# A change to a kernel

A Trainium2 kernel in raw Bass. Each change is traced through the code before it is run; then its result is given, and at the end why.

## The inputs

From the reference program:

~~~python
D_MODEL = 1024
BATCH = 1
SEQ = 256
DEPTH = 1
ATT_HEAD_DIM = 128
ATT_HEADS = 8
ATT_WIDTH = ATT_HEADS * ATT_HEAD_DIM
MOBA_BLOCK = 256
MOBA_TOPK = 3
MOBA_QCHUNK = 64
REL_BUCKETS = 32
REL_MAX_DIST = 2048
MLSTM_HEADS = 4
MLSTM_WIDTH = D_MODEL
MLSTM_HEAD_DIM = MLSTM_WIDTH // MLSTM_HEADS
MLSTM_CHUNK = 64
QKV_BLOCK = 4
CONV_WIDTH = 4
MIX_WIDTH = ATT_WIDTH + MLSTM_WIDTH
IN_COLS = 4 * ATT_WIDTH + 2 * MLSTM_WIDTH
RMS_EPS = 1e-6
LN_EPS = 1e-5
_first_inputs = first_inputs
_narrow_inputs = first_inputs
CHUNK = 64
Q_BLOCK = 128
HEAD_DIM = 64
N_DIFF_HEADS = 4
N_SB_HEADS = 8
DIFF_WIDTH = N_DIFF_HEADS * 2 * HEAD_DIM
SB_WIDTH = N_SB_HEADS * HEAD_DIM
MIX_WIDTH_2 = DIFF_WIDTH + SB_WIDTH
IN_WIDTH = 3 * MIX_WIDTH_2
D_FF = 4 * D_MODEL
ROPE_THETA = 10000.0
NORM_EPS = 1e-6
N_MOD = 6
DEPTH_3 = 2
MEM_LEN = 256
MEM_HEADS = 4
MEM_WIDTH = MEM_HEADS * HEAD_DIM
MIX_WIDTH_3 = D_MODEL
CONV_CH = MIX_WIDTH_3 - MEM_WIDTH
CONV_WIDTH_3 = 31
SWA_Q_HEADS = 12
WINDOW = 128
def setup_inputs(seed=0):
    out = dict(first_inputs(seed))
    for name, value in second_inputs(seed + 1).items():
        if name != "x":
            out[name + "_2"] = value
    for name, value in third_inputs(seed + 2).items():
        if name != "x":
            out[name + "_3"] = value
    return out
def setup_inputs(seed=0):
    import zlib
    import numpy as np
    out = dict(_drawn_inputs(seed))
    spreads = {}
    factors = {'mix_norm_g_2': 6.391,
     'lambda_q1_2': 3.499,
     'lambda_k1_2': 3.386,
     'lambda_k2_2': 3.326,
     'diff_subln_g_2': 3.196,
     'ffn_norm_g_2': 3.861,
     'mem_norm_g_3': 2.861,
     'mem_k_norm_g_3': 4.863,
     'cv_memq_norm_g_3': 5.591,
     'sw_k_norm_g_3': 2.979,
     'sw_memq_norm_g_3': 6.935}
    for name, (base, spread) in spreads.items():
        noise = np.random.default_rng([zlib.crc32(name.encode()), seed]).standard_normal(out[name].shape)
        drawn = base * np.exp(spread * noise) if base else spread * noise
        out[name] = jnp.asarray(drawn.astype(out[name].dtype))
    for name, factor in factors.items():
        out[name] = (out[name] * factor).astype(out[name].dtype)
    return out
~~~

## The kernel

This version passes the check below. Parts that the changes do not touch are left out, as marked.

~~~python
from contextlib import ExitStack
import numpy as np
import concourse.bass as bass
from concourse import mybir
F32 = mybir.dt.float32
F32R = mybir.dt.float32r
I32 = mybir.dt.int32
ALU = mybir.AluOpType
ACT = mybir.ActivationFunctionType
AX = mybir.AxisListType.X
P = 128
S = 256
NT = S // P
D = 1024
KC = D // P
# ... lines 16 to 49 left out
SPLIT_SLOTS = 3
# ... lines 51 to 109 left out
    at, out, n = {}, [], 0
    parts = {k: parts[k] for k in EARLY + tuple(k for k in parts if k not in EARLY)}
    for k, a in parts.items():
        at[k] = (n, n + a.shape[1])
# ... lines 114 to 139 left out
    def sig(self, name, *key, by=1):
        self.n[name] = self.n.get(name, 0) + by
        self.seen[(name,) + key] = self.n[name]
        return Signal(name, self.sem(name), self.value(name, self.n[name]), self.n[name])
    def at(self, name, *key):
        v = self.known.seen[(name,) + key] if self.known else 1
        return self.sem(name), self.value(name, v)
# ... lines 147 to 149 left out
class Jobs:
# ... lines 151 to 154 left out
    def bank(self, *key):
        return self.number(*key) % 4
    def fill(self, pe, *key):
        n = self.n
        self.seen[key] = n
        self.n += 1
        if n >= 4:
            name = f"drained{n % 4}"
            pe.wait_ge(self.c.sem(name), self.c.value(name, n // 4))
        return n % 4
# ... lines 165 to 169 left out
    def full(self, *key):
        n = self.number(*key)
        name = f"filled{n % 4}"
        return self.c.sem(name), self.c.value(name, n // 4 + 1)
    def free(self, *key):
        n = self.number(*key)
        name = f"drained{n % 4}"
        self.c.n[name] = max(self.c.n.get(name, 0), n // 4 + 1)
        return Signal(name, self.c.sem(name), self.c.value(name, n // 4 + 1), n // 4 + 1)
    def emptied(self, *key):
        n = self.number(*key)
        name = f"drained{n % 4}"
        return self.c.sem(name), self.c.value(name, n // 4 + 1)
# ... lines 183 to 186 left out
    def free(self, key, signal):
        n = self.number[key]
        self.freed[n] = (signal.name, signal.base)
    def half_free(self, hp, signal):
        self.halves[hp] = (signal.name, signal.base)
    def half_wait(self, hp, ahead=0):
# ... lines 193 to 214 left out
def program(nc, A, out, const_at, known=None, upto=9):
    c = Count(known[0] if known else None)
    J = Jobs(c, known[1] if known else None)
    W = Stream(c, known[2] if known else None)
    ctx = ExitStack()
    with ctx:
# ... lines 221 to 232 left out
        ident, ones = C("ident"), C("ones")
# ... lines 234 to 264 left out
        xtr = sb("xtr", 8, 8)
# ... lines 266 to 292 left out
        with ExitStack() as phase:
            def se(name, *shape, dt=F32):
                return phase.enter_context(nc.sbuf_tensor(name, [P, *shape], dt))
            w_hi, w_lo = se("w_hi", SPLITS, PIECE // 2, dt=F32R), se("w_lo", SPLITS, PIECE // 2, dt=F32R)
            with ExitStack() as inner:
# ... lines 298 to 304 stand in the diff
                return phase.enter_context(nc.sbuf_tensor(name, [P, *shape], dt))
            x_hi, x_lo = sm("x_hi", MSLOTS, PIECE // 2), sm("x_lo", MSLOTS, PIECE // 2)
            act_hi, act_lo = sm("act_hi", 8, P), sm("act_lo", 8, P)
            hg_hi, hg_lo = sm("hg_hi", KC, P), sm("hg_lo", KC, P)
            ey_hi, ey_lo, ey = sm("ey_hi", D), sm("ey_lo", D), sm("ey", D, dt=F32)
# ... lines 310 to 312 left out
        ps = [ctx.enter_context(nc.psum_tensor(f"bank{i}", [P, 512], F32)) for i in range(4)]
        acc = [ctx.enter_context(nc.psum_tensor(f"sum{i}", [P, 512], F32)) for i in range(4)]
# ... lines 315 to 318 left out
        def U(unit, *dims, off=0):
            n = int(np.prod(dims))
            v = arena[:, unit * 1024 + off:unit * 1024 + off + n]
            return v.rearrange("p (a b) -> p a b", a=dims[0]) if len(dims) == 2 else v
# ... lines 323 to 325 left out
        mix1 = U(2, 16, S)
# ... lines 327 to 331 left out
        relbias = U(6, HEADS1, 384)
        qT, kT, vt = U(12, 8, S), U(0, 8, S), U(10, NT, D)
        xmT, xcT, vm = U(12, 8, S), U(2, 8, S), U(10, NT, D)
        qmT, kmT, vmT = U(6, 8, S), U(8, 8, S), logit[:, :, :].rearrange("p a (b n) -> p (a b) n", n=S)
        vrows = [U(15, P, off=P * g) for g in range(4)]
        qraw, kraw = U(12, 2, 512), probT
        qdT, kdT, vd = U(0, 4, S), U(1, 4, S), U(2, NT, 512)
        sqT, skT, sv = U(3, 4, S), U(4, 4, S), U(5, NT, 512)
        mix2 = U(12, 8, S)
        dlogit = U(9, 6, 512)
        gm, gf = U(15, D), U(14, D)
        sz = [U(9, 2, 384), U(11, 2, 384, off=256), U(0, 2, 384)]
        sx = [U(9, 2, 384, off=768), nrm[:, 0, 0:768].rearrange("p (a b) -> p a b", a=2), U(1, 2, 384)]
        sl = [U(10, 2, 384, off=512), nrm[:, 1, 0:768].rearrange("p (a b) -> p a b", a=2), U(2, 2, 384)]
        adasum = [U(14, 512), U(14, 512, off=512), junk[:, 0:512], junk[:, 512:1024]]
        def tile(stage):
            return dlogit if stage in ("d", "dd") else logit
        memkT, memv = U(15, 2, S), U(15, NT, 256, off=512)
        memx, memT = U(12, NT, D), U(12, KC, S)
        uT, cT = U(0, CC, S), U(2, CC, S)
        mqT, mq2 = U(4, 2, S), U(4, 512, off=512)
        sg3 = U(8, 4, 512)
        lnw = U(10, 2, S)
        over_h = dT_hi[:, :, :].rearrange("p (a b) n -> p a (b n)", a=2)
        over_p = probT_r[:, :, :].rearrange("p a b -> p (a b)")
        cv_hi = {0: (d_hi[:, 0, :], d_hi[:, 1, :]), 1: (d_hi[:, 2, :], over_p), 2: (over_h[:, 0, :], over_h[:, 1, :])}
        mix3_hi = [dT_lo[:, k, :] for k in range(CC)]
        mix3_lo = [dT_lo[:, 6 + k, :] for k in range(2)] + [mix3_low[:, k, :] for k in range(4)]
        sq3 = U(5, CC, S)
# ... lines 361 to 366 stand in the diff
        swv = U(3, NT, 256)
        swk_rows = [U(2, 2, S, off=512), U(4, 2, S, off=512)]
        memk_rows = [U(1, 2, S, off=512), U(3, 2, S, off=512)]
        swsq = [U(7, 512), U(7, 512, off=512), U(12, 512), U(12, 512, off=512)]
        rms8 = U(11, 3, S)
        swbias = [U(5, 384, off=384 * h) for h in range(5)] + [U(8, 384, off=384 * h) for h in range(7)]
# ... lines 373 to 407 left out
        def _(sp):
            for t in range(NT):
                sp.dma_start(xres[:, t, :], A["x"].rearrange("a (t p) d -> p (a t) d", p=P)[:, t, :]).then_inc(c.sem(f"x_in{t}"), 16)
            for dst, src in vload[0][1]:
                sp.dma_start(dst, src).then_inc(c.sem("vrows_in0"), 16)
            base = [None]
            def piece(key, *loads):
# ... lines 415 to 428 left out
                for dst, src in loads:
                    sp.dma_start(dst(ring[:, s, :]), src).then_inc(c.sem(f"landed{s}"), 16)
                    W.slot[s] += 16
                W.landing[key] = (s, W.slot[s])
            def shaped(a, b, lo=0, hi=None):
                return lambda slot: slot[:, 0:a * b].rearrange("p (a b) -> p a b", a=a)[:, :, lo:b if hi is None else hi]
            def columns(name, w, col, cols=512):
                v = w.rearrange("(k p) n -> p k n", p=P)
                if cols == 256:
# ... lines 438 to 443 left out
            def ffn(stage, **weights):
                for p, (name, g) in enumerate(FFN[stage]):
                    if len(W.ffn_key(stage, p)) == 2:
                        chunk_rows(name, weights[name], g)
                    else:
                        columns(name, weights[name], 256 * g, 256)
            for i, g in enumerate(B1_ORDER):
# ... lines 451 to 453 left out
                if i == 1:
                    sp.dma_start(consts[:, 2 * P:n_early], A["consts"][:, 2 * P:n_early]).then_inc(c.sem("consts_in"), 16)
                    for x in range(1, 4):
                        for dst, src in vload[x][1]:
                            sp.dma_start(dst, src).then_inc(c.sem(f"vrows_in{x}"), 16)
# ... lines 459 to 469 left out
            if upto >= 2:
# ... lines 471 to 474 left out
                ffn("ff", ff1=A["w_ff1_2"][0], ff2=A["w_ff2_2"][0])
            if upto >= 3:
# ... lines 477 to 483 left out
                ffn("dn", gate=A["cv_w_gate_3"][0], up=A["cv_w_up_3"][0], down=A["cv_w_down_3"][0])
# ... lines 485 to 496 left out
            if upto >= 5:
                base[0], slot0 = W.n, list(W.slot)
                gate, up, down = (A[f"sw_we_{x}_3"].rearrange("a e (k p) n -> (a e) p k n", p=P) for x in ("gate", "up", "down"))
# ... lines 500 to 533 left out
        def _(pe):
# ... lines 535 to 548 left out
            def done(last, *key):
                s = J.filled(*key)
                last.then_inc(s.sem, 1)
                return s
            def free(keys, signal):
                for k in keys:
                    W.free(k, signal)
# ... lines 556 to 566 left out
            def turn_x(stage, idle=(0, 0)):
                banks = [J.fill(pe, stage, q) for q in range(KC // 2)]
# ... lines 569 to 603 left out
            def in_half(hp):
                g, half = hp // 4, hp % 4
                tok, banks = W2_ORDER[g] in (1024, 2560), acc[2 * (g % 2):2 * (g % 2) + 2]
                if half == 0 and g >= 2:
                    pe.wait_ge(*c.at("wide_free", g - 2, 1))
                if g == 0:
                    pe.wait_ge(*c.at("h_split", "mix2", half))
                pe.wait_ge(*c.at("d_lo", hp))
                hi, lo = (w[:, hp % SPLIT_SLOTS, :].rearrange("p (k n) -> p k n", k=2) for w in (d_hi, d_lo))
                for q in range(2):
                    for k in range(2):
                        kk = 2 * half + k
# ... lines 616 to 621 left out
                        else:
                            for j in range(2):
                                x, cols = o[:, j * S:(j + 1) * S], slice(q * S + j * P, q * S + (j + 1) * P)
# ... lines 625 to 689 left out
            banks = [J.fill(pe, "pre", q) for q in range(KC // 2)]
# ... lines 691 to 815 left out
            def b1_out(k):
                first, last_ = k == B1_ORDER_OUT[0], k == B1_ORDER_OUT[-1]
                lo = ring_r[:, W.place(("w_out", k)), :].rearrange("p (k n) -> p k n", k=2)
                for t in range(NT):
                    for h in range(2):
                        for j in range(2):
# ... lines 822 to 825 left out
                            hi, cs = rows_hi[k][j], slice(h * 512, (h + 1) * 512)
# ... lines 827 to 857 left out
            def stick_sums(i):
                pe.wait_ge(*c.at("log1m_ready", i))
                for h in (2 * i, 2 * i + 1):
# ... lines 861 to 863 left out
                    mm(ps[b][:, P:S], ones, l1[:, S:S + P], start=False, stop=True)
# ... lines 865 to 958 left out
            def ffn(stage):
# ... lines 960 to 962 left out
                def used(hp, last, job=None):
                    s = done(last, *job) if job else c.sig("ff_used", stage, hp)
                    if not job:
                        last.then_inc(s.sem, 1)
                    W.halves[stage, hp] = (s.name, s.base)
                n = FFN[stage][-1][1] + 1
                for p, (name, g) in enumerate(FFN[stage]):
                    rows = len(W.ffn_key(stage, p)) == 2
# ... lines 971 to 977 stand in the diff
                                t, h = x // 2, x % 2
                                for half in range(2):
                                    hi, lo = split(2 * p + half)
                                    tok = slice(half * S + t * P, half * S + (t + 1) * P)
                                    for y, (a, w) in enumerate(((f_hi, hi), (f_hi, lo), (f_lo, hi))):
                                        last = mm(acc[x][:, :], a[:, g % 4, tok], w[:, h * 512:(h + 1) * 512],
                                                  start=False, stop=(half == 1 and y == 2))
                                    if x == 3:
                                        used(2 * p + half, last)
# ... lines 987 to 989 left out
                        for half in range(2):
                            hp = 2 * p + half
                            hi, lo = split(hp)
                            for t in range(NT):
                                tok = slice(half * S + t * P, half * S + (t + 1) * P)
                                for x, (a, w) in enumerate(((f_hi, hi), (f_hi, lo), (f_lo, hi))):
                                    for h in range(2):
                                        last = mm(acc[2 * t + h][:, :], a[:, g % 4, tok], w[:, h * 512:(h + 1) * 512],
                                                  start=(g + half + x == 0), stop=False)
                            used(hp, last)
                    else:
                        for half in range(2):
                            hp = 2 * p + half
                            hi, lo = split(hp)
                            hi, lo = (w.rearrange("p (k n) -> p k n", k=4) for w in (hi, lo))
                            for k in range(4):
                                kk = 4 * half + k
                                if p == 0 and stage == "dn":
                                    pe.wait_ge(*c.at("h_split", "cvf", kk))
# ... lines 1009 to 1019 stand in the diff
                pe.wait_ge(*c.at("normed", "mem"))
                turn("mem", nrm)
            turn_x("ffn2", (2, 5))
            keep_busy(4)
            ffn("ff")
# ... lines 1025 to 1035 left out
            def mem_attend(stage, qsrc):
                attend(stage, MEMH, T512,
                       lambda h, t, dst, nk: mm(dst, qsrc[64 * (h % 2):64 * (h % 2) + 64, h // 2, t * P:(t + 1) * P],
# ... lines 1039 to 1091 left out
            for k in range(CC):
                pe.wait_ge(*c.at("cmean_in", k))
                last = mm(ps[b][:, 0:S], ones, cT[:, k, :], start=(k == 0), stop=(k == CC - 1))
# ... lines 1095 to 1098 left out
            for t in range(NT):
# ... lines 1100 to 1103 left out
                if t == 0:
                    b = J.fill(pe, "cvar")
                    for k in range(CC):
                        pe.wait_ge(*c.at("cvar_in", k))
                        var = mm(ps[b][:, 0:S], ones, sq3[:, k, :], start=(k == 0), stop=(k == CC - 1))
# ... lines 1109 to 1112 left out
            for k in range(3):
                lo = ring_r[:, W.place(("cv_out", k)), :].rearrange("p (k n) -> p k n", k=2)
                for t in range(NT):
                    for h in range(2):
                        for j in range(2):
# ... lines 1118 to 1121 left out
                            hi, cs = cv_hi[k][j], slice(h * 512, (h + 1) * 512)
                            mm(acc[2 * t + h][:, :], m_hi, hi[:, cs], start=False, stop=False)
                            mm(acc[2 * t + h][:, :], m_hi, lo[:, j, cs], start=False, stop=False)
                            last = mm(acc[2 * t + h][:, :], m_lo, hi[:, cs], start=False, stop=(k == 2 and j == 1))
# ... lines 1126 to 1132 left out
            ffn("dn")
# ... lines 1134 to 1144 left out
            def rms_rows(g, banks):
# ... lines 1146 to 1236 left out
            banks = [J.fill(pe, "moe", q) for q in range(KC // 2)]
# ... lines 1238 to 1304 left out
            with pe.Fori(0, n_rounds) as r:
# ... lines 1306 to 1315 left out
                def widen(key, weight, g):
                    b = J.fill(pe, key, g)
                    for q in range(4):
                        hp = 2 * ROUND_PIECES.index((weight, g, q // 2)) + q % 2
                        hi, lo = split(hp)
                        if key == "xg" and g == 0 and q % 2 == 0:
                            pe.wait_ge(*c.before("gathered", "next", q // 2))
                        for j in range(2):
                            k = 2 * q + j
                            cols = slice(j * 512, (j + 1) * 512)
# ... lines 1326 to 1334 left out
                def narrow(g):
                    pe.wait_ge(*J.emptied("xt", g))
                    for k in range(4 * g, 4 * g + 4):
                        hp = 2 * ROUND_PIECES.index(("xdown", k // 2)) + k % 2
                        hi, lo = split(hp)
# ... lines 1340 to 1391 left out
        def _(act):
            def do(ins, s=None):
                s = s or c.sig("act_step")
                ins.then_inc(s.sem, 1)
                act.wait_ge(s.sem, s.val)
# ... lines 1397 to 1408 left out
            def copy(dst, key, cols=512, lo=0, rows=slice(0, P), func=ACT.Copy):
                act.wait_ge(*J.full(*key))
                do(f(dst, ps[J.bank(*key)][rows, lo:lo + cols], func), J.free(*key))
# ... lines 1412 to 1423 left out
            def probs_T(stage, h, segs, prev):
                if h >= 2:
                    act.wait_ge(*J.full(prev, h - 2))
                copy(probT[:, h % 2, 0:P * sum(nk for _, _, nk in segs)], (stage + "T", h), P * sum(nk for _, _, nk in segs))
            def head_rms(stage, raws, q0=0):
                for q, raw in enumerate(raws, q0):
                    if q >= 2:
                        act.wait_ge(*J.full(stage, q - 2))
                    do(f(hsq[:, q % 2, :], raw, ACT.Square), c.sig("squares", stage, q))
                    act.wait_ge(*J.full(stage, q))
# ... lines 1434 to 1481 left out
            act.wait_ge(*J.full("mO", MH - 1))
# ... lines 1483 to 1490 left out
            def rows_high(k):
                key, n = ("w_out", k), B1_ORDER_OUT.index(k)
                act.wait_ge(*W.ready(key))
                if n == len(B1_ORDER_OUT) - 2:
                    act.wait_ge(*J.full("b1S", HEADS1 // 2 - 1))
                    act.wait_ge(*J.full("ada", ADA[11]))
                elif n >= 2:
                    if n == len(B1_ORDER_OUT) - 1:
                        act.wait_ge(*J.full("b1S", HEADS1 - 1))
# ... lines 1500 to 1527 left out
            def gains(stage, gain):
                for q in (1, 3):
                    act.wait_ge(*J.full(stage, q))
# ... lines 1531 to 1533 left out
            def high_gains(stage, gain, shift=None, hi=hT_hi):
                def take(q):
                    act.wait_ge(*J.full(stage, q))
                    for j in range(2):
                        k, x = 2 * q + j, hparts[q][:, j * S:(j + 1) * S]
                        b = ps[J.bank(stage, q)][:, j * S:(j + 1) * S]
                        do(f(x, b, ACT.Identity, scale=gain(k), bias=shift(k)) if shift else f(x, b, ACT.Copy, scale=gain(k)),
                           J.free(stage, q) if j else None)
                def high_part(q):
                    act.wait_ge(*J.emptied(stage, q))
                    do(f(pair(hi, q), hparts[q], ACT.Copy), c.sig("h_high", stage, q))
# ... lines 1545 to 1551 left out
            def split_high(upto):
                for hp in range(split_at[0], upto):
# ... lines 1554 to 1559 left out
                    go(f(d_hi[:, hp % SPLIT_SLOTS, :], ring[:, W.place(key), lo:lo + PIECE // 2], ACT.Copy), c.sig("d_hi", hp))
# ... lines 1561 to 1576 left out
            def take_wide(g, *dsts):
                for q, dst in enumerate(dsts):
                    act.wait_ge(*c.at("wide_done", g, q))
                    do(f(dst, acc[2 * (g % 2) + q][:, :], ACT.Copy), c.sig("wide_free", g, q))
            def both(x):
                return x.rearrange("p a b -> p (a b)")
            def softplus(i):
# ... lines 1584 to 1588 left out
                do(f(x, x, ACT.Ln, bias=ones[:, 0:1]), c.sig("softplus", i))
# ... lines 1590 to 1594 left out
            def stick_take(i):
                for h in (2 * i, 2 * i + 1):
                    m = 64 * (h % 2)
                    copy(mix2[m:m + 64, 4 + h // 2, :], ("sbo", h), S, rows=slice(m, m + 64))
# ... lines 1599 to 1647 left out
            act.wait_ge(*J.full("ddO", NDIFF - 1))
            def high_parts(stage):
                at_ = [0]
                def high(upto):
                    for hp in range(at_[0], min(upto, 2 * len(FFN[stage]))):
                        key = W.ffn_key(stage, hp // 2)
                        if hp % 2 == 0:
                            act.wait_ge(*W.ready(key))
                        if hp >= SPLITS:
                            act.wait_ge(*W.ffn_used(stage, hp - SPLITS))
                        lo = (hp % 2) * (PIECE // 2)
# ... lines 1659 to 1677 stand in the diff
            roots("cv", 0, 1)
            copy(pair(memkT, 0), ("memk", 0))
            copy(memv[:, :, :].rearrange("p a b -> p (a b)"), ("memv",))
            gains("cv", lambda k: vec("cv_attn_norm_g_3", k))
# ... lines 1682 to 1687 left out
            def memory(stage):
                for i in range(MEMH + 3):
# ... lines 1690 to 1693 left out
                    if i >= 3:
                        m, h = 64 * ((i - 3) % 2), i - 3
                        copy(mix3[m:m + 64, 6 + h // 2, :], (stage + "O", h), S, rows=slice(m, m + 64))
            def taps(first, end):
                for n in range(first, end):
# ... lines 1699 to 1702 left out
                    go(f(diag[:, n % DIAGS, :], ident, ACT.Copy, scale=col), c.sig("tap_ready", n))
            taps(0, DIAGS)
            copy(pair(mqT, 0), ("cvp", 6))
            head_rms("cvq2", [pair(mqT, 0)], 1)
            def gate(g):
                key = ("cvp", 3 + g)
                act.wait_ge(*J.full(*key))
# ... lines 1710 to 1712 left out
            gate(0)
            cm_exps(0)
            cm_exps(1)
            gate(1)
            copy(probT[:, 0, :], ("cmT", 0))
            copy(probT[:, 1, :], ("cmT", 1))
            cm_exps(2)
            cm_exps(3)
            copy(mix3[:, 6, :], ("cmO", 0), S)
            copy(probT[:, 0, :], ("cmT", 2))
            copy(probT[:, 1, :], ("cmT", 3))
            gate(2)
            copy(mix3[:, 7, :], ("cmO", 1), S)
            def cv_high(k):
                act.wait_ge(*W.ready(("cv_out", k)))
                for j in range(2):
                    go(f(cv_hi[k][j], ring[:, W.place(("cv_out", k)), j * D:(j + 1) * D], ACT.Copy), c.sig("cv_high", k, j))
# ... lines 1730 to 1736 left out
            act.wait_ge(*J.full("cvar"))
            do(f(lnw[:, 1, :], ps[J.bank("cvar")][:, 0:S], ACT.Sqrt, scale=1.0 / CONV, bias=C("eps")[:, 1:2]), J.free("cvar"))
            do(f(sg3[:, 3, 0:1], ones[:, 0:1], ACT.Silu))
            flat = lambda v: v.rearrange("p a b -> p (a b)")
            for k in range(CC):
                act.wait_ge(*c.at("conv_normed", k))
                do(f(mix3[:, k, :], cT[:, k, :], ACT.Silu, scale=vec("cv_ln_g_3", k), bias=vec("cv_ln_b_3", k)),
                   c.sig("conv_act", k))
            high = high_parts("dn")
            high(SPLITS)
            do(f(st[:, 62:63], st[:, 63:64], ACT.Sqrt))
            roots("cvf", 0, 1)
            for q in range(KC // 2):
                act.wait_ge(*J.full("cvf", q))
                for j in range(2):
# ... lines 1752 to 1758 stand in the diff
                act.wait_ge(*J.full(*key))
                x = ps[J.bank(*key)]
                if n == 4:
                    act.wait_ge(*J.full("swr", 0))
                do(f(swsq[n % 4], x[:, :], ACT.Square), c.sig("sw_squares", n))
                for i, (dst, lo, cols, gain) in enumerate(parts):
                    do(f(dst, x[:, lo:lo + cols], ACT.Copy, scale=vec(gain)), J.free(*key) if i == len(parts) - 1 else None)
            def sw_root(g):
                act.wait_ge(*J.full("swr", g))
# ... lines 1768 to 1779 left out
            for i in range(SW_PAIRS + SM_PAIRS + 2):
                if i < SW_PAIRS + SM_PAIRS:
# ... lines 1782 to 1796 left out
                    else:
                        do(f(m[:, 12:13], m[:, 12:13], ACT.Copy), c.sig("pair_exp", i))
                if i == 1:
                    copy(flat(swv), ("swv",))
                if i >= 2:
                    if i >= 4:
                        act.wait_ge(*J.full("aO", i - 4))
                    for h in (2 * i - 4, 2 * i - 3):
                        n = 384 if i - 2 < SW_PAIRS else 512
                        copy(logit[:, h % 4, 0:n], ("aT", h), n)
            if upto < 5:
                return
            for hp in range(AHEAD):
# ... lines 1810 to 1812 left out
                go(f(x_hi[:, hp, :], ring[:, s, lo:lo + PIECE // 2], ACT.Copy), c.sig("hi_ready", "first", hp))
            do(f(aT[:, 510:511], ones[:, 0:1], ACT.Sqrt))
            roots("moe", 0, 1)
            gains("moe", lambda k: vec("sw_ffn_norm_g_3", k))
            copy(aT[0:NEXP, 0:S], ("router",), S, rows=slice(0, NEXP))
            do(f(aT[:, 510:511], ones[:, 0:1], ACT.Exp))
            act.wait_ge(*c.at("router_max"))
            for t in range(NT):
                do(f(rt[:, 2, t, :], rt[:, 0, t, :], ACT.Exp, bias=xtr[:, t, 0:1]), c.sig("exp_done", "router") if t else None)
            for q in range(2):
                act.wait_ge(*J.full("hgfirst", q))
                do(f(flat(hg_hi[:, 4 * q:4 * q + 4, :]), ps[J.bank("hgfirst", q)][:, :], ACT.Copy), c.sig("gather_high", "first", q))
            act.wait_ge(*c.at("rounds_ready"))
            n_rounds = act.value_load(ridi[0:1, 15:16], min_val=NEXP, max_val=NROUND)
            with act.Fori(0, n_rounds) as r:
                c.enter(r)
                at_, next_ = [AHEAD], [0]
                def high(upto):
                    for hp in range(at_[0], upto):
# ... lines 1832 to 1835 left out
                        go(f(x_hi[:, hp % MSLOTS, :], ring[:, s, lo:lo + PIECE // 2], ACT.Copy), c.sig("hi_ready", hp))
                    at_[0] = upto
                def high_next(upto):
                    for hp in range(next_[0], upto):
# ... lines 1840 to 1843 left out
                        go(f(x_hi[:, hp % MSLOTS, :], ring[:, s, lo:lo + PIECE // 2], ACT.Copy), c.sig("hi_ready", hp))
                    next_[0] = upto
                def act_high(g):
                    act.wait_ge(*J.full("xt", g))
                    do(f(flat(act_hi[:, 4 * (g % 2):4 * (g % 2) + 4, :]), ps[J.bank("xt", g)][:, :], ACT.Copy), c.sig("act_high", g))
                do(f(esg[:, 0, 0:1], ones[:, 0:1], ACT.Silu))
                high(6)
# ... lines 1851 to 1853 left out
                for h in range(2):
                    do(f(ey[:, h * 512:(h + 1) * 512], acc[h][:, :], ACT.Copy, scale=gcol[:, 0:1]), c.sig("ey_ready") if h else None)
                for g in range(GROUPS):
                    first = 2 * ROUND_PIECES.index(("xgate", g, 0))
                    high(first + 10)
                    if g >= 2:
                        act.wait_ge(*J.emptied("xu", g - 2))
                    copy(esg[:, g % 2, :], ("xg", g), func=ACT.Silu)
                    if g:
                        act_high(g - 1)
                high(HALVES)
                act_high(GROUPS - 1)
                high_next(AHEAD - 1)
                for q in range(2):
                    act.wait_ge(*J.full("hgnext", q))
                    do(f(flat(hg_hi[:, 4 * q:4 * q + 4, :]), ps[J.bank("hgnext", q)][:, :], ACT.Copy), c.sig("gather_high", "next", q))
# ... lines 1870 to 1873 left out
            for h in range(2):
                act.wait_ge(*(c.at("piece_used", "xdown", FFE // P - 1) if h else c.at("half_summed")))
                do(f(ey_hi[:, h * 512:(h + 1) * 512], acc[h][:, :], ACT.Copy, scale=gcol[:, 0:1]), c.sig("ey_high_end", h))
            c.loop = None
            act.wait_ge(*c.at("mask_turned"))
            do(f(pmT[:, :], acc[2][:, 0:S], ACT.Copy), c.sig("mask_ready"))
        @block.vector
        def _(dve):
            v = nc.vector
            def do(ins, s=None):
                s = s or c.sig("vec_step")
                ins.then_inc(s.sem, 1)
                dve.wait_ge(s.sem, s.val)
# ... lines 1887 to 1890 left out
            def bank(*key):
                dve.wait_ge(*J.full(*key))
                return ps[J.bank(*key)]
# ... lines 1894 to 1897 left out
            def norm(stage, src, dst=nrm, before=lambda t: None):
# ... lines 1899 to 1903 left out
                for t in range(NT):
                    dve.wait_ge(*c.at("rstd", stage, t))
                    do(v.tensor_scalar(dst[:, t, :], src[:, t, :], st[:, s0 + 2 + t:s0 + 3 + t], None, ALU.mult),
                       c.sig("normed", stage) if t else None)
            def gains(stage, gain, shift=None, n=KC, dst=hT, k0=0, every=1):
                for q in range(0, n // 2, every):
                    b = bank(stage, q)
                    for j in range(2):
                        k = 2 * q + j
                        do(v.tensor_scalar(dst[:, k0 + k, :], b[:, j * S:(j + 1) * S], gain(k), shift(k) if shift else None,
# ... lines 1914 to 1919 left out
                    do(v.tensor_scalar(x, b[:, 0:n], scale, None, ALU.mult), J.free(stage + "S", i))
                else:
                    do(v.scalar_tensor_tensor(x, b[:, 0:n], scale, bias, ALU.mult, ALU.add), J.free(stage + "S", i))
# ... lines 1923 to 1943 left out
            def add_sums(stage, into, last, gate=None):
                def add(t, h):
                    dve.wait_ge(*(c.at(*last) if t + h == 2 else c.at("sums", stage, 2 * t + h)))
                    x, a = xres[:, t, h * 512:(h + 1) * 512], acc[2 * t + h][:, :]
                    if gate is not None:
                        do(v.tensor_tensor(junk[:, 0:512], a, gate[:, h * 512:(h + 1) * 512], ALU.mult))
# ... lines 1950 to 1957 left out
            def scale_x(stage, t, h):
                r = st[:, 4 * NORMS.index(stage) + 2 + t:4 * NORMS.index(stage) + 3 + t]
                cs = slice(h * 512, (h + 1) * 512)
# ... lines 1961 to 1981 left out
            def split_gains(stage, gain, shift=None, hi=hT_hi, lo=hT_lo):
# ... lines 1983 to 1988 left out
                for q in range(KC // 2):
                    dve.wait_ge(*c.at("h_high", stage, q))
                    do(v.tensor_tensor(pair(lo, q), hparts[q], pair(hi, q).bitcast(F32), ALU.subtract), c.sig("h_split", stage, q))
            def split(hi, lo, x, s):
                do(v.tensor_copy(hi, x))
                do(v.tensor_tensor(lo, x, hi.bitcast(F32), ALU.subtract), s)
            def low_parts(stage):
                at_ = [0]
                def low(upto):
                    for hp in range(at_[0], min(upto, 2 * len(FFN[stage]))):
                        key = W.ffn_key(stage, hp // 2)
                        dve.wait_ge(*c.at("ff_hi", stage, hp))
                        lo, s = (hp % 2) * (PIECE // 2), c.sig("ff_lo", stage, hp)
                        v.tensor_tensor(w_lo[:, hp % SPLITS, :], ring[:, W.place(key), lo:lo + PIECE // 2],
                                        w_hi[:, hp % SPLITS, :].bitcast(F32), ALU.subtract).then_inc(s.sem, 1)
                        if hp % 2:
# ... lines 2005 to 2010 stand in the diff
                split(f_hi[:, g % 4, :], f_lo[:, g % 4, :], ffa[stage][:, g % 2, :], c.sig("f_ready", stage, g))
            do(v.memset(st[:, 63:64], RMS_EPS))
            do(v.memset(half_c[:, :], -0.5), c.sig("exponent"))
            s = c.sig("lo_ready", "credit", by=HALVES)
            v.memset(xtr[:, 7, :], 0.0).then_inc(s.sem, HALVES)
# ... lines 2016 to 2031 left out
            def ada_sum(*places):
                for x in places:
                    if x >= 4:
                        dve.wait_ge(*J.full("ada", ADA[x - 4]))
# ... lines 2036 to 2046 left out
            def ada(*places):
                ga, ra = vat["ada_b_2"]
                for g in (ADA[x] for x in places):
                    b, part, half = bank("ada", g), g // 2, g % 2
                    if part in (2, 5):
                        if half == 0:
                            dve.wait_ge(c.sem("gates_bias_in"), 16 if part == 2 else 32)
                        x = (gm if part == 2 else gf)[:, half * 512:(half + 1) * 512]
                        do(v.tensor_tensor(x, x, b[:, :], ALU.add), J.free("ada", g))
                    else:
                        o = 8 * {0: 0, 1: 1, 3: 2, 4: 3}[part] + 4 * half
# ... lines 2058 to 2096 left out
            do(v.tensor_copy(mcol[:, 0, 0:1], ones[:, 0:1]), c.sig("a_rows"))
# ... lines 2098 to 2273 left out
            for hp in range(n_halves):
# ... lines 2275 to 2294 left out
                if hp == 15:
                    dve.wait_ge(*J.full("sbo", 1))
# ... lines 2297 to 2304 left out
                if hp == 19:
                    stick_mask(3)
                    dve.wait_ge(*J.full("sbo", 5))
# ... lines 2308 to 2312 left out
                if hp == 22:
                    dve.wait_ge(*J.full("sbo", NSB - 1))
# ... lines 2315 to 2327 left out
            low = low_parts("ff")
# ... lines 2329 to 2331 left out
            low(2)
            subln_gain(1)
            low(4)
            norm_x("ffn2", add_sums("b2", "ffn2", ("piece_used", "b2", OUT2[-1]), gm), late=True)
            split_gains("ffn2", lambda k: modc[:, 24 + k:25 + k], lambda k: modc[:, 16 + k:17 + k])
# ... lines 2337 to 2345 stand in the diff
                        norm("mem", memx)
                    if g == 12 and upto >= 3:
                        gains("mem", lambda k: vec("mem_norm_g_3", k), dst=memT)
            add = add_sums("ff", "final2", ("ff_used", "ff", 2 * len(FFN["ff"]) - 1), gf)
            def final2(t, h):
# ... lines 2351 to 2394 left out
            def conv_ready(ks):
                for k in ks:
                    dve.wait_ge(*c.at("conv_step", k, CONVW - 1))
                    do(v.tensor_copy(xtr[:, 6, k:k + 1], ones[:, 0:1]), c.sig("cmean_in", k))
# ... lines 2399 to 2434 left out
            def cv_low(k):
                for j in range(2):
                    dve.wait_ge(*c.at("cv_high", k, j))
                    x, cs = W.place(("cv_out", k)), slice(j * D, (j + 1) * D)
# ... lines 2439 to 2456 left out
            low = low_parts("dn")
            low(SPLITS)
            norm_x("cvf", add_sums("cv", "cvf", ("piece_used", "cv", 2)), late=True)
            for q in range(KC // 2):
                dve.wait_ge(*c.at("h_high", "cvf", q))
                for j in range(2):
                    k = 2 * q + j
                    s = c.sig("h_split", "cvf", k)
                    v.scalar_tensor_tensor(hT_lo[:, k, :], ps[J.bank("cvf", q)][:, j * S:(j + 1) * S], vec("cv_ffn_norm_g_3", k),
                                           hT_hi[:, k, :].bitcast(F32), ALU.mult, ALU.subtract).then_inc(s.sem, 1)
# ... lines 2467 to 2476 stand in the diff
                return
            gains("sw", lambda k: vec("sw_attn_norm_g_3", k), every=2)
            do(v.tensor_scalar(fsink[:, :], sinkb[:, :], -1.0, None, ALU.mult))
            def rms_invert(g):
                dve.wait_ge(*J.emptied("swr", g))
                do(v.reciprocal(rms8[0:8, g, :], rms8[0:8, g, :]), c.sig("rms_rows", g))
            def rms_apply(g, y, *parts):
                b = bank("swb", g, y)
                for i, (x, lo, cols) in enumerate(parts):
                    do(v.tensor_tensor(x, x, b[:, lo:lo + cols], ALU.mult), J.free("swb", g, y) if i == len(parts) - 1 else None)
            def group_ready(g):
# ... lines 2488 to 2492 left out
                for y in range(2):
                    rows = slice(H64 * y, H64 * (y + 1))
                    do(v.tensor_tensor(swk_rows[g][rows, y, :], swk[rows, g, :], b[rows, S:2 * S], ALU.mult), J.free("swb", g, 1) if y else None)
                do(v.tensor_copy(xtr[:, 6, g:g + 1], ones[:, 0:1]), c.sig("sw_ready", g))
# ... lines 2497 to 2500 left out
            for i in range(SW_PAIRS + SM_PAIRS + 3):
# ... lines 2502 to 2521 left out
                if i == 2:
                    rms_apply(2, 0, (pair(mqT, 0), 0, 512))
                    do(v.tensor_copy(xtr[:, 6, 2:3], ones[:, 0:1]), c.sig("sw_ready", 2))
# ... lines 2525 to 2542 left out
            bigs, count, rank = xtr[:, 4, :], xtr[:, 3, :], xtr[:, 2, :]
# ... lines 2544 to 2546 left out
            do(v.memset(xtr[:, 5, 0:1], float(NEXP)))
            norm_x("moe", add_sums("so", "moe", ("piece_used", "so", 3)), between=widen_gain)
            gains("moe", lambda k: vec("sw_ffn_norm_g_3", k), every=2)
            dve.wait_ge(*J.full("moe", 3))
# ... lines 2551 to 2565 left out
            do(v.tensor_reduce(xtr[:, 0:NT, 0], l, AX, ALU.max, negate=True), c.sig("router_max"))
# ... lines 2567 to 2581 left out
            def gathered(key):
                for q in range(2):
# ... lines 2584 to 2586 left out
                    do(v.tensor_copy(xtr[:, 6, 3:4], ones[:, 0:1]), c.sig("gathered", key, q))
            b = bank("slots")
            do(v.tensor_copy(pos[:, 0, :, 0:NEXP], b[:, 0:16].rearrange("p (t e) -> p t e", t=NT)))
            dispatch(slice(0, 1), "dispatch_ready", "first")
# ... lines 2591 to 2593 left out
            do(v.tensor_reduce(xtr[:, 0:NT, 1], rt[:, 4, :, :], AX, ALU.add))
            do(v.reciprocal(xtr[:, 0:NT, 2], xtr[:, 0:NT, 1]))
            do(v.tensor_tensor(pos[:, 2, :, 0:NEXP], rt[:, 4, :, :], spread(xtr[:, 0:NT, 2], 8), ALU.mult))
            select_gate(slice(0, 1), c.sig("first_selected"))
# ... lines 2598 to 2671 left out
        def _(pool):
            g = nc.gpsimd
            def do(ins, s=None):
                s = s or c.sig("pool_step")
                ins.then_inc(s.sem, 1)
                pool.wait_ge(s.sem, s.val)
# ... lines 2678 to 2692 left out
            pool.wait_ge(*J.full("ada", ADA[9]))
# ... lines 2694 to 2758 left out
def build(core, inputs, upto=9):
    table, const_at = constants()
    known = None
    for _ in range(2):
# ... lines 2763 to 2766 left out
        for name, a in arrays.items():
            A[name] = nc.dram_tensor(f"in_{name}", a.shape, F32, kind="ExternalInput").ap()
# ... lines 2769 to 2777 left out
~~~

## The check

Each version is built for the chip and then run in the instruction-level simulator with its race detector on. The run must end, and the outputs must be finite and agree with the reference within bounds. A version can fail by a data race, a semaphore race, a deadlock, NaN or inf, wrong values, a read of memory that it has not written, or a refusal by the build. The simulator fills memory that was never written with NaN and refuses most reads of bytes that still belong to an earlier tile.

## Change 1, to the kernel above

~~~diff
--- before.py
+++ after.py
@@ -298,7 +298,8 @@
                 def sf(name, *shape, dt=F32R):
                     return inner.enter_context(nc.sbuf_tensor(name, [P, *shape], dt))
                 sf("units_12_to_15", 4 * 1024, dt=F32)
-                hT_hi, hT_lo = sf("hT_hi", KC, S), sf("hT_lo", KC, S)
+                hT_hl = sf("hT_hl", 2, KC, S)
+                hT_hi, hT_lo = hT_hl[:, 0, :, :], hT_hl[:, 1, :, :]
                 f_hi, f_lo = sf("f_hi", 4, 512), sf("f_lo", 4, 512)
         with ExitStack() as phase:
             def sm(name, *shape, dt=F32R):
@@ -361,6 +362,7 @@
         mix3 = U(13, 8, S)
         diag = U(12, DIAGS, P)
         ffa = {"ff": U(15, 2, 512), "dn": U(12, 2, 512)}
+        up_cross = U(13, 512)
         hsq = U(7, 2, 512)
         rsw = U(11, 2, 512)
         swq, swk = U(0, 6, S), U(2, 2, S)
@@ -971,7 +973,7 @@
                     if rows:
                         pe.wait_ge(*c.at("f_ready", stage, g))
                     else:
-                        b = J.fill(pe, name, g)
+                        banks = [J.fill(pe, name, g, j) for j in range(2)]
                     if rows:
                         if g == n - 1:
                             for x in range(2 * NT):
@@ -1009,11 +1011,13 @@
                                 elif p == 0 and kk % 2 == 0:
                                     pe.wait_ge(*c.at("h_split", "ffn2", kk // 2))
                                 for j in range(2):
-                                    o, cols = ps[b][:, j * S:(j + 1) * S], slice(j * P, (j + 1) * P)
-                                    mm(o, hi[:, k, cols], hT_hi[:, kk, :], start=(kk + j == 0), stop=False)
-                                    mm(o, hi[:, k, cols], hT_lo[:, kk, :], start=False, stop=False)
-                                    last = mm(o, lo[:, k, cols], hT_hi[:, kk, :], start=False, stop=(kk == KC - 1 and j == 1))
-                            used(hp, last, (name, g) if half else None)
+                                    o, cols = ps[banks[j]], slice(j * P, (j + 1) * P)
+                                    mm(o[:, :].rearrange("p (a n) -> p a n", a=2), hi[:, k, cols], hT_hl[:, :, kk, :],
+                                       start=(kk == 0), stop=False)
+                                    last = mm(o[:, 0:S], lo[:, k, cols], hT_hi[:, kk, :], start=False, stop=(kk == KC - 1))
+                                    if kk == KC - 1 and j == 0:
+                                        done(last, name, g, 0)
+                            used(hp, last, (name, g, 1) if half else None)
                     if (stage, name, g) == ("ff", "ff1", 12) and upto >= 3:
                         turn_memory()
             def turn_memory():
@@ -1659,19 +1663,30 @@
                         go(f(w_hi[:, hp % SPLITS, :], ring[:, W.place(key), lo:lo + PIECE // 2], ACT.Copy), c.sig("ff_hi", stage, hp))
                         at_[0] = hp + 1
                 return high
-            def ffn(stage, high, name_in, func):
+            def cross(dst, name, g):
+                for j in range(2):
+                    act.wait_ge(*J.full(name, g, j))
+                    do(f(dst[:, j * S:(j + 1) * S], ps[J.bank(name, g, j)][:, S:2 * S], ACT.Copy), c.sig("cross", name, g, j))
+            def ffn(stage, high):
                 for p, (name, g) in enumerate(FFN[stage]):
                     high(2 * p + SPLITS + 1)
-                    if name == name_in:
+                    x = ffa[stage][:, g % 2, :]
+                    if name in ("ff1", "gate"):
                         if g >= 2:
                             act.wait_ge(*c.at("f_ready", stage, g - 2))
-                        copy(ffa[stage][:, g % 2, :], (name, g), func=func)
+                        cross(x, name, g)
+                    if name == "up":
+                        act.wait_ge(*c.at("gate_sum", g))
+                        do(f(x, x, ACT.Silu), c.sig("gate_act", g))
+                        if g >= 1:
+                            act.wait_ge(*c.at("f_ready", stage, g - 1))
+                        cross(up_cross, name, g)
             high = high_parts("ff")
             high(SPLITS)
             do(f(st[:, 62:63], st[:, 63:64], ACT.Sqrt))
             roots("ffn2", 0, 1)
             high_gains("ffn2", lambda k: modc[:, 24 + k:25 + k], lambda k: modc[:, 16 + k:17 + k])
-            ffn("ff", high, "ff1", ACT.Relu)
+            ffn("ff", high)
             if upto < 3:
                 return
             roots("final2", 0, 1)
@@ -1752,7 +1767,7 @@
                     k = 2 * q + j
                     do(f(hT_hi[:, k, :], ps[J.bank("cvf", q)][:, j * S:(j + 1) * S], ACT.Copy, scale=vec("cv_ffn_norm_g_3", k)),
                        c.sig("h_high", "cvf", q) if j else None)
-            ffn("dn", high, "gate", ACT.Silu)
+            ffn("dn", high)
             if upto < 4:
                 return
             def sw_take(key, n, *parts):
@@ -2005,6 +2020,12 @@
                             W.free(key, s)
                         at_[0] = hp + 1
                 return low
+            def add_main(x, name, g, s=None):
+                for j in range(2):
+                    y = x[:, j * S:(j + 1) * S]
+                    dve.wait_ge(*c.at("cross", name, g, j))
+                    do(v.tensor_tensor(y, y, ps[J.bank(name, g, j)][:, 0:S], ALU.add), J.free(name, g, j))
+                return x
             def f_split(stage, g):
                 if g >= 4:
                     dve.wait_ge(*W.ffn_used(stage, 2 * FFN[stage].index((FFN[stage][-1][0], g - 4)) + 1))
@@ -2337,9 +2358,8 @@
             for p, (name, g) in enumerate(FFN["ff"]):
                 low(2 * p + SPLITS + 1)
                 if name == "ff1":
-                    x = ffa["ff"][:, g % 2, :]
-                    dve.wait_ge(*J.emptied("ff1", g))
-                    do(v.tensor_tensor(x, x, x, ALU.mult))
+                    x = add_main(ffa["ff"][:, g % 2, :], "ff1", g)
+                    do(v.scalar_tensor_tensor(x, x, 0.0, x, ALU.max, ALU.mult))
                     f_split("ff", g)
                     if g == 8 and upto >= 3:
                         dve.wait_ge(c.sem("mem_in"), 16)
@@ -2467,10 +2487,14 @@
                 do(v.tensor_copy(xtr[:, 6, 4:5], ones[:, 0:1]), J.free("cvf", q))
             for p, (name, g) in enumerate(FFN["dn"]):
                 low(2 * p + SPLITS + 1)
+                x = ffa["dn"][:, g % 2, :]
+                if name == "gate":
+                    add_main(x, "gate", g)
+                    do(v.tensor_copy(xtr[:, 6, 4:5], ones[:, 0:1]), c.sig("gate_sum", g))
                 if name == "up":
-                    x, b = ffa["dn"][:, g % 2, :], bank("up", g)
-                    dve.wait_ge(*J.emptied("gate", g))
-                    do(v.tensor_tensor(x, x, b[:, :], ALU.mult), J.free("up", g))
+                    add_main(up_cross, "up", g)
+                    dve.wait_ge(*c.at("gate_act", g))
+                    do(v.tensor_tensor(x, x, up_cross, ALU.mult))
                     f_split("dn", g)
             norm_x("sw", add_sums("dn", "sw", ("ff_used", "dn", 2 * len(FFN["dn"]) - 1)), late=True)
             if upto < 4:
~~~

### Trace

1. The hunks, in order.
 - Allocation: `hT_hi` and `hT_lo` become halves of one `hT_hl`.
 - Views: `up_cross = U(13, 512)` is new.
 - PE fill: each column piece takes two jobs, keys `(name, g, j)`.
 - PE body: one matmul of 512 columns with `hT_hl[:, :, kk, :]`, one of 256 with `lo`, and an extra `done` for j = 0.
 - ScalarE: `cross` replaces `copy`; new semaphores `cross` and `gate_act`; Silu is delayed; both call sites change.
 - VectorE: `add_main` adds and frees the banks; ff1 squares through `max, mult`; dn signals `gate_sum` and multiplies by `up_cross`.

2. Space. Before: 2 × 8 × 256 × 4 = 16384 bytes per partition. After: one tensor of 2 × 8 × 256 × 4 = 16384 bytes. `f_hi` starts where it did. `hT_hi[:, k, :]` on the view has the shape [P, 256], and slices by `pair` still name contiguous rows. Nothing grows, and `up_cross` lies inside the arena.

3. Matmul shapes. `o[:, :]` viewed as [P, 2, 256] is 512 fp32, exactly one 2 KiB bank. The moving operand `hT_hl[:, :, kk, :]` is [P, 2, 256] with a step of 2048 elements between the halves. The Trainium skill (TensorE) gives 512 as the moving maximum for all dtypes. Both operands take partitions from dim 0. Legal.

4. Does `start` leave a stale or cleared sum? For each j the bank is its own. At kk=0 the 512-wide matmul starts, overwriting all columns: 0:256 gets hi·h_hi, 256:512 gets hi·h_lo. Then `lo·h_hi` adds to 0:256. At kk=3 and kk=7 both add. The PSUM page of the Trainium skill says `first_mm` clears the bank's bits; here only the first matmul in the bank has it, and it writes every column. The three old products are all present, in two sums.

5. Is the missing `stop` on columns 256:512 a difference? The last matmul with stop covers only 0:256. The skill states that `last_mm` has no observable effect on hardware, and the data is already accumulated in order. The old code likewise put stop on only one half of a bank.

6. Do the reads in PE have their inputs? `h_hi` and `h_lo` of kk are now both read by the first matmul. The p == 0 waits stand before the j loop: `h_split "cvf", kk` or `h_split "ffn2", kk // 2` at even kk. The low half is written by the very instruction that signals, after reading the high half. Covered.

7. Signals of the fill. Take relative job numbers n=0 and 1 for the first piece: banks 0 and 1. At half 1, kk=7, j=0, the `lo` matmul gets `filled0`; at j=1 its own `last` gets `filled1` through `used(..., (name, g, 1))`. These are different instructions. Half 0 signals `ff_used` on kk=3, j=1, the last reader of that weight half. `W.halves` for half 1 holds the j=1 signal, again the last reader. MATMULs complete in program order by the skill, so slots are not released early.

8. Bank reuse. Jobs 0,1 are piece one, 2,3 piece two, 4,5 piece three. Piece three waits `drained0 >= 1` and `drained1 >= 1` (offsets aside). Each job is freed once: `J.free(name, g, j)` in `add_main`. ScalarE no longer frees, so no count is doubled. The VectorE increment comes after `cross`, which comes after ScalarE finished reading that bank, so one drain covers both readers.

9. Bank conflict? ScalarE reads bank j columns 256:512 and only on completion raises `cross`; VectorE waits on it before reading 0:256. While VectorE reads bank 0 ScalarE may read bank 1, and PE may still write bank 1 while ScalarE reads bank 0; different banks. The same bank is never touched by two engines at once.

10. ff arithmetic. x = cross + main, then `(x max 0) * x`, the square of the relu. One PSUM input in the add, none in the second. In-place operands coincide exactly and each `do` waits on itself. The slot `g % 2` is rewritten only after `f_ready g-2`, which follows the last read by `split`.

11. dn order for g=0. ScalarE writes x and raises `cross`; VectorE adds, then its tick raises `gate_sum`; ScalarE waits, applies Silu to the complete sum, raises `gate_act`; then it writes `up_cross`; VectorE adds the up main part, waits `gate_act`, multiplies. For g=1 ScalarE waits `f_ready 0` before rewriting `up_cross`, and VectorE's product of g=0 precedes that. At a middle g=5 it is `f_ready 4`; the last g is alike. No unordered pair.

12. Deadlock with half as many jobs in flight? In dn, gate g+1 needs gate g drained. VectorE does this in piece gate g, needing only `cross gate g`, whose ScalarE side needs `f_ready g-2`. ScalarE at up g waits `gate_sum g`; VectorE reaches it after `low(2p + SPLITS + 1)`, whose `ff_hi` ScalarE issued in the same earlier `high`. That `high` waits for half 2p, and PE's fill for piece p needs only earlier pieces drained. `f_split` g waits for the row piece g-4; PE can get there unless rows lag columns by over five groups. The list FFN is left out, but four `f_hi` slots imply a shorter lag.

13. Memory turn after ff1 12: its four jobs need ff1 12 drained. VectorE runs `add_main` for 12 before `gains("mem", ...)`, and `normed "mem"` was produced at g == 8. No cycle.

14. Is unit 13 free in dn? `mix3` covers units 13 and 14. For `cv_out` with k in `range(3)`, PE reads `mix3_hi` and `mix3_lo`, which lie elsewhere, so the reads of `mix3` precede those matmuls, the sums, `cvf` and hence ScalarE's first `cross` into unit 13. The next writes of `mix3` come in the sw stage, after dn's sums. `ffa["dn"]` ends with unit 12, `swsq` is in 7 and 12. The printed views show no other live owner; lines left out could hold a load there, but nothing printed suggests one. Each half of `up_cross` (0:256, 256:512) is written before its first read.

15. Weighing. The riskiest access is ScalarE's write of `up_cross` for the next group, closed by `act.wait_ge(*c.at("f_ready", stage, g - 1))`; bank sharing is closed by `dve.wait_ge(*c.at("cross", name, g, j))`. What stays open is confined to omitted lines: among others, stray uses of old job keys, and the semaphore total with three more. The forecast is a pass.

Verdict before the run: it passes the check (chance of passing: 84 in 100).

### Result

The version passed the check.

## Why change 1 passed

A near version was refused by the build:

~~~text
AssertionError: tensor_tensor: in0 and in1 cannot both be in PSUM; an instruction reads at most one non-scalar input from PSUM (copy one to SBUF first)
  line 2784, in build: known = program(nc, A, out, const_at, known, upto)
  line 1882, in program: @block.vector
  line 2349, in _: add_halves(x, "ff1", g)
  line 2013, in add_halves: do(v.tensor_tensor(dst[:, j * S:(j + 1) * S], b[:, 0:S], b[:, S:2 * S], ALU.add), J.free(name, g, j))
~~~

From that version to this one (the hunks that bear on the fault; 2 others are left out):

~~~diff
--- before.py
+++ after.py
@@ -363,4 +363,5 @@
         diag = U(12, DIAGS, P)
         ffa = {"ff": U(15, 2, 512), "dn": U(12, 2, 512)}
+        up_cross = U(13, 512)
         hsq = U(7, 2, 512)
         rsw = U(11, 2, 512)
@@ -1663,10 +1664,22 @@
                         at_[0] = hp + 1
                 return high
-            def ffn(stage, high, name_in, func):
+            def cross(dst, name, g):
+                for j in range(2):
+                    act.wait_ge(*J.full(name, g, j))
+                    do(f(dst[:, j * S:(j + 1) * S], ps[J.bank(name, g, j)][:, S:2 * S], ACT.Copy), c.sig("cross", name, g, j))
+            def ffn(stage, high):
                 for p, (name, g) in enumerate(FFN[stage]):
                     high(2 * p + SPLITS + 1)
-                    if name == name_in:
+                    x = ffa[stage][:, g % 2, :]
+                    if name in ("ff1", "gate"):
+                        if g >= 2:
+                            act.wait_ge(*c.at("f_ready", stage, g - 2))
+                        cross(x, name, g)
+                    if name == "up":
                         act.wait_ge(*c.at("gate_sum", g))
-                        do(f(ffa[stage][:, g % 2, :], ffa[stage][:, g % 2, :], func), c.sig("gate_act", g))
+                        do(f(x, x, ACT.Silu), c.sig("gate_act", g))
+                        if g >= 1:
+                            act.wait_ge(*c.at("f_ready", stage, g - 1))
+                        cross(up_cross, name, g)
             high = high_parts("ff")
             high(SPLITS)
@@ -2008,10 +2021,10 @@
                         at_[0] = hp + 1
                 return low
-            def add_halves(dst, name, g, s=None):
+            def add_main(x, name, g, s=None):
                 for j in range(2):
-                    b = bank(name, g, j)
-                    do(v.tensor_tensor(dst[:, j * S:(j + 1) * S], b[:, 0:S], b[:, S:2 * S], ALU.add), J.free(name, g, j))
-                if s:
-                    do(v.tensor_copy(xtr[:, 6, 4:5], ones[:, 0:1]), s)
+                    y = x[:, j * S:(j + 1) * S]
+                    dve.wait_ge(*c.at("cross", name, g, j))
+                    do(v.tensor_tensor(y, y, ps[J.bank(name, g, j)][:, 0:S], ALU.add), J.free(name, g, j))
+                return x
             def f_split(stage, g):
                 if g >= 4:
@@ -2346,6 +2359,5 @@
                 low(2 * p + SPLITS + 1)
                 if name == "ff1":
-                    x = ffa["ff"][:, g % 2, :]
-                    add_halves(x, "ff1", g)
+                    x = add_main(ffa["ff"][:, g % 2, :], "ff1", g)
                     do(v.scalar_tensor_tensor(x, x, 0.0, x, ALU.max, ALU.mult))
                     f_split("ff", g)
@@ -2478,12 +2490,10 @@
                 x = ffa["dn"][:, g % 2, :]
                 if name == "gate":
-                    add_halves(x, "gate", g, c.sig("gate_sum", g))
+                    add_main(x, "gate", g)
+                    do(v.tensor_copy(xtr[:, 6, 4:5], ones[:, 0:1]), c.sig("gate_sum", g))
                 if name == "up":
-                    for j in range(2):
-                        b, y = bank("up", g, j), x[:, j * S:(j + 1) * S]
-                        do(v.tensor_tensor(b[:, 0:S], b[:, 0:S], b[:, S:2 * S], ALU.add))
-                        if j == 0:
-                            dve.wait_ge(*c.at("gate_act", g))
-                        do(v.tensor_tensor(y, y, b[:, 0:S], ALU.mult), J.free("up", g, j))
+                    add_main(up_cross, "up", g)
+                    dve.wait_ge(*c.at("gate_act", g))
+                    do(v.tensor_tensor(x, x, up_cross, ALU.mult))
                     f_split("dn", g)
             norm_x("sw", add_sums("dn", "sw", ("ff_used", "dn", 2 * len(FFN["dn"]) - 1)), late=True)
~~~

The sum is split over two column ranges of one PSUM bank, so the easiest break is in joining them on VectorE. The near version added them directly: `do(v.tensor_tensor(dst[:, j * S:(j + 1) * S], b[:, 0:S], b[:, S:2 * S], ALU.add), J.free(name, g, j))`. The build's message refuses exactly this: both inputs "cannot both be in PSUM". Its dn branch held the same form, `b[:, 0:S], b[:, 0:S], b[:, S:2 * S]`, but the build stopped at ff1 first. The PSUM page of the Trainium skill gives the same rule and says trn2 reads the second such input as zeros.

In the passing version ScalarE's `cross` first copies columns `S:2 * S` to SBUF, and `add_main` computes `y + ps[J.bank(name, g, j)][:, 0:S]`, with one PSUM input. `dve.wait_ge(*c.at("cross", name, g, j))` orders that add after ScalarE's read of the same bank and after its write of `y`, so no bank conflict or race arises. `J.free` follows the add, so the bank is refilled only after both readers. `up_cross` is protected by `act.wait_ge(*c.at("f_ready", stage, g - 1))`.

The trace in hindsight. The forecast was right. Step 10 decided it ("One PSUM input in the add, none in the second"), with step 9 for the bank order; step 11 extends the order to dn, but step 15 ranked other accesses as riskiest. One phrase is false: step 12, "half as many jobs in flight". Four jobs still fit the four banks; it is the column pieces in flight that fall from four to two. Step 12's lag bound "over five groups" rests on the left-out order of `FFN` and on `SPLITS`, and is a guess. Step 14 rests partly on left-out lines for the reads of `mix3` and other loads into unit 13. The pass settles, for the simulator, the doubts on deadlock, unit 13, old job keys and the semaphore total.

To carry over. When a change splits an accumulation into two column ranges of a PSUM bank, check that the VectorE instruction joining them takes at most one tensor input from PSUM, and that a wait orders it after the other engine's read of that bank.
